# A change to a kernel

A Trainium2 kernel in Tile. Each change is traced through the code before it is run; then its result is given, and at the end why.

## The inputs

From the reference program:

~~~python
D_MODEL = 1024
BATCH = 1
SEQ = 256
DEPTH = 2
GRID_W = 64
N_META = 16
HEAD_DIM = 64
ATTN_HEADS = 8
ATTN_KV_HEADS = 2
ATTN_GROUP = ATTN_HEADS // ATTN_KV_HEADS
ATTN_WIDTH = ATTN_HEADS * HEAD_DIM
ATTN_KV_WIDTH = ATTN_KV_HEADS * HEAD_DIM
NA_HEADS = 8
NA_WIDTH = NA_HEADS * HEAD_DIM
NA_KH_MAX = 8
NA_KW = 16
Q_BLOCK = 128
ROPE_THETA = 10000.0
EPS = 1e-6
IN_SPLITS = (ATTN_WIDTH, ATTN_KV_WIDTH, ATTN_KV_WIDTH, ATTN_WIDTH,
             NA_WIDTH, NA_WIDTH, NA_WIDTH, NA_WIDTH, D_MODEL, D_MODEL)
IN_COLS = ATTN_WIDTH * 2 + ATTN_KV_WIDTH * 2 + NA_WIDTH * 4 + D_MODEL * 2
DEPTH_2 = 1
PLE_DIM = 256
D_FF = 2816
GLA_HEADS = 4
GLA_DK = 128
GLA_DV = 256
GLA_LOWRANK = 16
GLA_TAU = 16.0
GLA_CHUNK = 64
DSA_HEADS = 8
DSA_LATENT = 128
IDX_HEADS = 8
IDX_DIM = 64
TOPK_MAX = 256
REL_BUCKETS = 32
REL_MAX_DIST = 128
D_IN = sum(IN_SIZES)
_drawn_inputs = setup_inputs
def setup_inputs(seed=0):
    out = dict(first_inputs(seed))
    for name, value in second_inputs(seed + 1).items():
        if name != "x":
            out[name + "_2"] = value
    return out
def setup_inputs(seed=0):
    import zlib
    import numpy as np
    out = dict(_drawn_inputs(seed))
    spreads = {}
    factors = {'norm_g': 3.783,
     'q_norm_g': 8.0,
     'k_norm_g': 8.0,
     'na_rpb': 4.697,
     'gla_alpha_b_2': 4.781,
     'gla_out_norm_2': 3.929,
     'ckv_norm_2': 5.708,
     'ffn2_norm_2': 3.33,
     'ple_norm_2': 6.654}
    for name, (base, spread) in spreads.items():
        noise = np.random.default_rng([zlib.crc32(name.encode()), seed]).standard_normal(out[name].shape)
        drawn = base * np.exp(spread * noise) if base else spread * noise
        out[name] = __import__('jax').numpy.asarray(drawn.astype(out[name].dtype))
    for name, factor in factors.items():
        out[name] = (out[name] * factor).astype(out[name].dtype)
    return out
~~~

## The kernel

This version passes the check below. Parts that the changes do not touch are left out, as marked.

~~~python
from contextlib import ExitStack
from inspect import isgenerator
import numpy as np
import concourse.bass as bass
import concourse.tile as tile
from concourse import mybir
from concourse._compat import with_exitstack
F32 = mybir.dt.float32
F32R = mybir.dt.float32r
I32 = mybir.dt.int32
U8 = mybir.dt.uint8
AF = mybir.ActivationFunctionType
OP = mybir.AluOpType
AX = mybir.AxisListType
PSUM = bass.MemoryType.PSUM
# ... lines 16 to 19 left out
P = 128
# ... lines 21 to 37 left out
_W = {"c0": (("ident", 128), ("avg", 8)), "c1": (("cos", NT), ("sin", NT), ("winmask", 320)),
# ... lines 39 to 47 left out
def hybrid_kernel(ctx: ExitStack, tc: tile.TileContext, wst, xt, pt, gains, c0, c1, c2, lmaskc, alpha, relb, rpb, gfin, out):
    nc = tc.nc
    V, S, G, PE = nc.vector, nc.scalar, nc.gpsimd, nc.tensor
# ... lines 51 to 64 left out
        return ps.tile([P, 512], F32, tag=tag, name=nm(tag), bufs={"mm": 3, "at": 4, "st": 1}[tag])
    def view(ap, dims):
        return bass.AP(tensor=ap.tensor, offset=ap.offset, ap=[ap.ap[0]] + dims)
    def mm(o, l, r, start=True, stop=True):
        PE.matmul(o, l, r, start=start, stop=stop)
# ... lines 70 to 80 left out
    def split_hi(c, o=0, w=CH):
        if c < n_chunk:
            if o == 0:
                his[c] = room(c, "whi")
            s = slice(o * P, (o + w) * P)
            S.activation(his[c][:, s], raws[c][:, s], AF.Copy)
    def split_lo(c, o=0, w=CH):
        if c < n_chunk:
            if o == 0:
                los[c] = room(c, "wlo")
            s = slice(o * P, (o + w) * P)
# ... lines 92 to 111 left out
        pe.mode = mode
        return pe, *rest
    def flush(most=99):
        gs = []
        while pending and (pending[0][2] is None or pending[0][2]()) and most > 0:
# ... lines 117 to 121 left out
        while gs:
            gs = [g for g in gs if next(g, gs) is not gs]
# ... lines 124 to 130 left out
    def defer(f):
        if late[0] is None:
# ... lines 133 to 135 left out
    def tick(c=None):
        late[0] = []
        advance(True)
        if c is not None:
            split_hi(c)
        if c is not None and FIRST_C <= c < FIRST_C + 6:
# ... lines 142 to 145 left out
        else:
# ... lines 147 to 150 left out
            if c is not None:
# ... lines 152 to 156 left out
    def spawn(name, g):
        def run():
            yield from g
        s = (name, run())
        sides.append(s)
    def finish(*names):
        while any(n not in done for n in names) or pending:
            tick()
    def step(pe=None, p1=None, p2=None):
        for f in (pe, p1, p2):
            if f and f is pe and firsts[0] is not None:
                firsts[0].append((getattr(f, "mode", FULL), f))
            elif f:
                f()
            yield
    def rest(n=1):
        for _ in range(3 * n):
            yield
    def lane(events):
        for k in range(max(e[0] for e in events) + 1):
            gs = [step(*f()) for j, f in events if j == k]
            for _ in range(3):
                for g in gs:
                    next(g)
                yield
    def weights(n):
        c, o = divmod(pos[0], CH)
        assert o + n <= CH
        pos[0] += n
        s = slice(o * P, (o + n) * P)
        return his[c][:, s], los[c][:, s]
    def used():
        c, o = divmod(pos[0], CH)
        if o == 0:
            his.pop(c - 1), los.pop(c - 1)
            tick(c + AHEAD - 1)
    def proj(acts, n, evac, need=None, work=1):
        b = bank("mm")[:, :n]
        last = len(acts) - 1
        for k in range(last + 1):
            xh, xl = acts[k]
            wh, wl = weights(1)
            mm(b, wh, xh[:, :n], start=k == 0, stop=False)
            mm(b, wh, xl[:, :n], start=False, stop=False)
            mm(b, wl, xh[:, :n], start=False, stop=k == last)
            if k == last:
                pending.append([evac, b, need, work])
            used()
    def triple(b, hl, wts, i, first, last):
        t = slice(i * P, (i + 1) * P)
        mm(b, hl[0][:, t], wts[0], start=first, stop=False)
        mm(b, hl[1][:, t], wts[0], start=False, stop=False)
        mm(b, hl[0][:, t], wts[1], start=False, stop=last)
    def split(x, scale, n=NT, pool=None):
        if pool:
            hi, lo = til([P, n], "hid", 44, F32R, pool), til([P, n], "hid", 44, F32R, pool)
        else:
            hi, lo = act(n, F32R), act(n, F32R)
        split_into((hi, lo), x, scale)
        return hi, lo
    def split_into(hl, x, scale, soon=False):
        S.activation(hl[0], x, AF.Copy, scale=scale)
        def lo():
            V.scalar_tensor_tensor(hl[1], x, scale, hl[0].bitcast(F32), op0=OP.mult, op1=OP.subtract)
        if soon:
            lo()
        else:
            defer(lo)
    def rsqrt(m, w, tag, between=()):
        y, t = til([P, w], "ny" + tag, 2), til([P, w], "nt" + tag, 2)
        V.tensor_scalar(y.bitcast(I32), m.bitcast(I32), -0.5, float(0x5F3759DF), op0=OP.mult, op1=OP.add)
        between = list(between)
        for _ in range(3):
            V.tensor_tensor(t, y, m, op=OP.mult)
            V.scalar_tensor_tensor(t, t, -0.5, y, op0=OP.mult, op1=OP.mult)
            V.scalar_tensor_tensor(y, t, 1.5, y, op0=OP.add, op1=OP.mult)
            if between:
                between.pop(0)()
        return y
    def rsqrt1(m, mh, between=()):
        y, t = til([P, 1], "nyf", 2, pool=q4), til([P, 1], "ntf", 2, pool=q4)
        V.tensor_scalar(y.bitcast(I32), m.bitcast(I32), -0.5, float(0x5F3759DF), op0=OP.mult, op1=OP.add)
        for k in range(3):
            V.scalar_tensor_tensor(t, y, mh, y, op0=OP.mult, op1=OP.mult)
            V.scalar_tensor_tensor(y, t, 1.5, y, op0=OP.add, op1=OP.mult)
            if k == 1:
# ... lines 243 to 251 stand in the diff
            self.xs, self.hl, self.accs, self.rb = [], [], [], None
        def add(self, x):
            self.parts(x)
            self.squares(self.k - 1)
        def parts(self, x):
            self.xs.append(x)
            g = self.g[:, self.k:self.k + 1]
            self.hl.append(split(x[:, :self.n], g, self.n))
            self.k += 1
        def squares(self, k):
            for i, g in enumerate((1.0,) if self.inner is None else (1.0, self.inner[:, k:k + 1])):
                sq = act(self.n) if k else til([P, NT], "sqacc", 2)[:, :self.n]
                S.activation(sq, self.xs[k][:, :self.n], AF.Square, scale=g)
                if k:
                    defer(lambda i=i, sq=sq: V.tensor_tensor(self.accs[i], self.accs[i], sq, op=OP.add))
                else:
# ... lines 268 to 274 stand in the diff
            v = til([P, 4], "nv", 2)
            def pe():
                G.memset(v, 1.0)
                for j, acc in enumerate(self.accs):
                    for i in range(nt):
                        w = min(P, n - i * P)
                        mm(b[:w, 4 * j + i:4 * j + i + 1], acc[:, i * P:i * P + w], one_x)
            def p1():
                V.tensor_scalar(v[:, :2], b[:, :2], EPS, None, op0=OP.add)
                if nt == 3:
                    V.tensor_scalar(v[:n - 256, 2:3], b[:n - 256, 2:3], EPS, None, op0=OP.add)
                self.v = v
                self.rc = rsqrt(v, 4, "v")
                if self.inner is not None:
                    self.outer = self.rc
                    u = til([P, 4], "nu")
                    V.reciprocal(u[:, :2], v[:, :2])
                    V.tensor_tensor(u[:, :2], u[:, :2], b[:, 4:6], op=OP.mult)
                    V.tensor_scalar(u[:, :2], u[:, :2], EPS, None, op0=OP.add)
                    self.rc = til([P, 4], "nrc")
                    V.tensor_tensor(self.rc[:, :2], self.outer[:, :2], rsqrt(u[:, :2], 2, "u"), op=OP.mult)
            yield from step(pe, p1)
            if not bc:
                return
# ... lines 299 to 307 stand in the diff
                if self.inner is not None:
                    self.orb = act(n)
                    S.activation(self.orb, bb[:, 256:256 + n], AF.Copy)
                self.rb = rb
            yield from step(pe, p1)
    def silu2(b, rb, n):
        z, t = act(n), act(n)
        V.tensor_tensor(z, b, rb, op=OP.mult)
        S.activation(t, z, AF.Tanh, scale=0.5)
        defer(lambda: V.scalar_tensor_tensor(t, t, 1.0, z, op0=OP.add, op1=OP.mult))
        return t
    def gate(b, rb, n, t=None):
        t = act(n) if t is None else t
        V.tensor_tensor(t, b, rb, op=OP.mult)
        S.activation(t, t, AF.Tanh, scale=0.5)
        return t
    cns = {}
    def load_consts(c, src, pool, w=None):
        t = til([P, C_OFF[c]], c, pool=pool)
        w = w or C_OFF[c]
        nc.sync.dma_start(t[:, :w], src[:, :w])
        for n, w in _W[c]:
            cns[n] = t[:, C_OFF[n][0]:C_OFF[n][0] + w]
    b1 = ctx.enter_context(ExitStack())
    q1 = b1.enter_context(tc.tile_pool(name="q1", bufs=1))
    gn = sb.tile([P, N_GAIN], F32, name="gn")
    til([P, 40], "pad0")
    xs = [act() for _ in range(8)]
    pieces = [(k * FIRST // CH, k * FIRST % CH, FIRST) for k in range(8)]
    S.dma_start(gn, gains)
    for k in range(8):
        nc.sync.dma_start(xs[k], xt[:, k, :])
        load(*pieces[k])
    zero, zb = act(), bank("st")
    V.memset(zero, 0.0)
    S.activation(act(1), zero[:, :1], AF.Copy)
    for _ in range(N_WARM):
        mm(zb[:, :NT], zero[:, :P], zero)
    til([P, 16], "pad1")
    norm = Norm(gn[:, G_NORM:], NT)
    for k, x in enumerate(xs):
        norm.parts(x)
        split_hi(*pieces[k])
        split_lo(*pieces[k])
        if k == 1:
            load_consts("c0", c0, sb)
            load_consts("c1", c1, q1, 2 * NT)
        if k == 3:
            nc.sync.dma_start(cns["winmask"], c1[:, 2 * NT:])
        if k > 4:
            norm.squares(k - 5)
    ptt = sb.tile([P, 2, NR], F32, tag="ptt", name="ptt")
    nc.sync.dma_start(ptt, pt)
    ident, avg = cns["ident"], cns["avg"]
    one_x, half_h, one_128, one_256, eps_x = avg[:, 0:1], avg[:, 1:3], avg[:, 3:4], avg[:, 4:5], avg[:, 5:7]
    def group(evacs):
        bs = [bank("at")[:, :NT] for _ in evacs]
        for k, (xh, xl) in enumerate(norm.hl):
            for b in bs:
                wh, wl = weights(1)
                mm(b, wh, xh, start=k == 0, stop=False)
                mm(b, wh, xl, start=False, stop=False)
                mm(b, wl, xh, start=False, stop=k == 7)
        c = pos[0] // CH
        for i in range(c):
            his.pop(i), los.pop(i)
        for o in (0, 4):
            split_hi(c, o, 4)
            split_lo(c, o, 4)
        for k in range(3, 8):
            norm.squares(k)
        split_hi(c + 1)
        split_lo(c + 1)
        pending.extend([e, b, None, 2] for e, b in zip(evacs, bs))
        held = pending[2:]
        del pending[2:]
        tick(c + 2)
        pending.extend(held)
    RW = 8 * 4 * 79
    pitch = RW + 32
    rows = []
    for l in range(2):
        t = dr.tile([P, pitch], F32, name=f"rows{l}")
        rows.append(t)
# ... lines 392 to 400 left out
    def load_rows(l):
        for qr in range(4):
            nc.sync.dma_start(bass.AP(tensor=rows[l].tensor, offset=rows[l].offset + 32 * qr * (pitch - 1),
# ... lines 404 to 407 left out
    def load_bias(l, bl):
        if l == 0:
            yield from load_rows(0)
        for c in range(2):
            t = til([P, 8, 176], "bias", 2, pool=q1)
            bl.append(t)
            for kr in range(4):
                nc.sync.dma_start(t[:, :, 40 * kr:40 * kr + 40],
                                  bass.AP(tensor=rows[l].tensor, offset=rows[l].offset + kr * 79 + 39 - 8 * c,
# ... lines 417 to 423 left out
    def softmax2(srcs, scales, outs, eng=None):
# ... lines 425 to 428 left out
        def p2():
            n = len(srcs)
            V.reciprocal(su[:, 2:2 + n], su[:, 0:n])
            if eng is None:
                for i, o in enumerate(outs):
                    V.tensor_scalar(o, o, su[:, 2 + i:3 + i], None, op0=OP.mult)
        if eng is S:
# ... lines 436 to 440 left out
    def layer(norm, l, nxt):
# ... lines 442 to 467 left out
        spawn(f"bias{l}", load_bias(l, bias))
        def stats():
            if l == 0:
                yield from rest()
                G.tensor_copy(accm, view(norm.accs[0][:, NR:NT], [[0, 8], [1, NM]]))
            yield from norm.stats()
        spawn(f"stats{l}", stats())
# ... lines 475 to 501 left out
        def side_a():
# ... lines 503 to 523 left out
            v, rc = norm.v, norm.rc
            def p1():
# ... lines 526 to 528 left out
                V.scalar_tensor_tensor(hm[:NM, 20:22], v[:NM, 2:3].to_broadcast([NM, 2]), EPS, st[:NM, 20:22],
                                       op0=OP.mult, op1=OP.add)
                if meta_q:
                    for kv in range(2):
                        s = slice(64 * kv, 64 * kv + 64)
# ... lines 534 to 541 left out
            kvs = [(slice(64 * kv, 64 * kv + 64), slice(NM * (1 - kv), NM * (1 - kv) + NT)) for kv in range(2)]
            def pe():
                hr = st8["hr"]
                bcast([hb[:, i] for i in range(3)], kb_)
                for i in range(3):
                    w = min(P, NT - i * P)
                    PE.transpose(bv[:w, i * P:i * P + P], st8["vraw"][:, i * P:i * P + w], ident)
            def p1():
                V.tensor_tensor(kT[:, NM:], st8["kr"], kb_[:, :NT], op=OP.mult)
                G.tensor_copy(kT[:, :NM], kT[:, NR + NM:])
                for i in range(3):
                    w = min(P, NT - i * P)
                    S.activation(va[:w, i], bv[:w, i * P:i * P + P], AF.Copy, scale=rc[:w, i:i + 1])
# ... lines 555 to 576 left out
            def meta_turn():
                b = bank("at")
                pt = pts["m"] = til([P, 3, P], "pmt", pool=q1)
                def pe():
                    for i in range(3):
                        w = min(P, NT - i * P)
                        PE.transpose(b[:w, i * P:(i + 1) * P], prs["m"][:, i * P:i * P + w], ident)
# ... lines 584 to 595 left out
            def turn(g):
# ... lines 597 to 600 left out
                q = slice(i * P, (i + 1) * P)
                def pe():
                    for j, o in enumerate((0, P, 304, 304 + P)):
                        PE.transpose(b[:, j * P:(j + 1) * P], pr[:, o:o + P], ident)
                    PE.transpose(b3[:48, :P], pr[:, NR:304], ident)
# ... lines 606 to 637 left out
        spawn(f"a{l}", side_a())
# ... lines 639 to 655 left out
        def parts(b, w):
            PE.transpose(b[:, :P], w[:, :P], ident)
            PE.transpose(b[:, P:256], w[:, 240:], ident)
            PE.transpose(b[:112, 256:384], w[:, P:240], ident)
# ... lines 660 to 684 left out
        def ev_qb(b):
# ... lines 686 to 692 left out
            if meta_q:
                for h in range(2):
                    s = slice(64 * h, 64 * h + 64)
# ... lines 696 to 698 left out
        spawn(f"vt{l}", vt_side())
# ... lines 700 to 703 left out
        def side_b():
# ... lines 705 to 717 left out
            def meta_turn():
                b = bank("at")
                pt = pts["m"] = til([P, P], "pmb", pool=q1)
                return (lambda: PE.transpose(b[:NM, :P], prs["m"], ident),
                        lambda: V.tensor_copy(pt[32:48], b[:NM, :P]))
            def scores(g):
# ... lines 724 to 727 left out
                w = slice(192 * c, 192 * c + 176)
                def pe():
                    for h, b in enumerate(bs):
                        s = slice(64 * h, 64 * h + 64)
# ... lines 732 to 740 left out
            def turn(g):
                b = bank("at")
                def pe():
                    parts(b, prb[g % NPB])
                def p1():
                    pt = pts[g] = ptb[g % 3]
                    S.activation(pt[:, :256], b[:, :256], AF.Copy)
                    for c in range(2):
                        k = slice(64 * c, 64 * c + 48)
                        V.tensor_copy(pt[k, (2 + c) * P:(3 + c) * P], b[k, 256:384])
                    if meta_q:
                        G.tensor_copy(pt[32:48, 4 * P:], pts["m"][32:48, NM * g:NM * g + NM])
                return pe, p1
            def outputs(t):
                o = bank("at")
                halves = [(slice(64 * h, 64 * h + 64), pts.pop(2 * t + h)) for h in range(2)]
                def pe():
                    for s, pt in halves:
                        mm(o[s, :n], vws[t][:112, 2, s], pt[:112, 2 * P:2 * P + n], stop=False)
                    for c in range(2):
                        for s, pt in halves:
                            mm(o[s, c * P:(c + 1) * P], vws[t][:, c, s], pt[:, c * P:(c + 1) * P], start=False, stop=c == 1)
                def p1():
                    oz = act(n)
                    nat = [[64, 4], [32, 2], [1, 32]]
                    V.tensor_tensor(view(oz, nat), view(o, [[32, 4], [128, 2], [1, 32]]), view(szb[t], nat), op=OP.mult)
                    if meta_q:
                        V.tensor_tensor(oz[:, NR:], o[:, NR:NT], szb[t][:, NR:], op=OP.mult)
                    ob.append(split(oz, 0.5, n))
                return tiled(COLS, pe, p1)
            ev = [(1 + 2 * g, lambda g=g: scores(g)) for g in range(8)]
            ev += [((10, 14, 17, 21)[t], lambda t=t: outputs(t)) for t in range(4)]
            ev += [(6 + 2 * g, lambda g=g: turn(g)) for g in range(8)]
            if meta_q:
                ev += [(0, meta_scores), (4, meta_turn)]
            yield from lane(ev)
        spawn(f"b{l}", side_b())
        for z in (sza, szb):
            for _ in range(4):
                proj(hl, n, lambda b, z=z: z.append(silu2(b, norm.rb[:, :n], n)))
        ga, gb, mix = [], [], []
        def gates(lst, k):
            for _ in range(k):
                proj(hl, n, lambda b: lst.append(gate(b, norm.rb[:, :n], n, til([P, NT], "gate", 16, pool=q1)[:, :n])))
        gates(ga, 8)
        gates(gb, 3)
        finish(f"a{l}")
        for j in range(8):
            def ev(b, j=j):
                V.scalar_tensor_tensor(ga[j], ga[j], 1.0, b, op0=OP.add, op1=OP.mult)
            proj(oa, n, ev)
        finish(f"b{l}")
        for j in range(8):
            def ev(b, j=j):
                V.scalar_tensor_tensor(gb[j], gb[j], 1.0, b, op0=OP.add, op1=OP.mult)
                yield
                V.tensor_tensor(ga[j], ga[j], gb[j], op=OP.add)
                yield
                mix.append((act(n, F32R), act(n, F32R)))
                if j == 7:
                    yield
                split_into(mix[-1], ga[j], 0.5, j > 5)
            proj(ob, n, ev)
            if j in (1, 3, 5):
                gates(gb, (0, 1, 0, 2, 0, 2)[j])
        finish()
        for j in range(8):
            def ev(b, j=j):
                x = act(n)
                V.tensor_tensor(x, b, norm.xs[j][:, :n], op=OP.add)
                nxt.add(x)
            proj(mix, n, ev)
        finish()
    nxt = Norm(gn[:, G_NORM + 8:], NT)
    layer(norm, 0, nxt)
    g2 = sb.tile([P, 8], F32, name="g2")
    G.tensor_tensor(g2, gn[:, G_FIN1:G_FIN1 + 8], gn[:, G_FFN1:G_FFN1 + 8], op=OP.mult)
    norm, nxt = nxt, Norm(g2, NR, gn[:, G_FIN1:])
    phl = [split(ptt[:, k], 0.5, NR) for k in range(2)]
    layer(norm, 1, nxt)
# ... lines 821 to 827 stand in the diff
                V.scalar_tensor_tensor(x, norm.xs[k], gn[:, G_FIN1 + k:G_FIN1 + k + 1], norm.orb,
                                       op0=OP.mult, op1=OP.mult)
                norm.xs[k] = x
            yield from step(None, None, p2)
    spawn("fin1", normed())
    def ffn(norm, nxt, pad=0):
        hl = norm.hl
        fs = ExitStack()
        q2 = fs.enter_context(tc.tile_pool(name=nm("q2"), bufs=1))
        if pad:
            til([P, pad], "padf", pool=q2)
        hid, zs = [], []
        def ev_g(b):
            z = act(NR)
            V.tensor_tensor(z, b, norm.rb, op=OP.mult)
            S.activation(z, z, AF.Silu)
            zs.append(z)
        def ev_u(b):
            z = zs.pop(0)
            V.tensor_tensor(z, b, z, op=OP.mult)
            hid.append(split(z, 0.5, NR, q2))
        for j in range(22):
            proj(hl, NR, ev_g, norm.ready)
            proj(hl, NR, ev_u)
        for j in range(8):
            def ev(b, j=j):
                x = act(NR)
                V.tensor_tensor(x, b, norm.rb, op=OP.mult)
                V.tensor_tensor(x, x, norm.xs[j], op=OP.add)
                nxt.add(x)
            proj(hid, NR, ev)
        finish()
        fs.close()
    ffn(norm, nxt, 32)
    norm, nxt = nxt, Norm(gn[:, G_FFN2:], NR)
    def mixer(norm, nxt):
        hl = norm.hl
        es = ExitStack()
        q3 = es.enter_context(tc.tile_pool(name="q3", bufs=1))
        ctxv = {}
        def small(shape, tag, bufs=1):
            return til(shape, tag, bufs, pool=q3)
        def big(dt=F32):
            return til([P, 4 * NR], "big", 10, dt, q3)
        spawn("mstats", norm.stats())
        load_consts("c2", c2, q3)
        tri, causal = cns["tri"], cns["causal"]
        al = small([P, 512], "al")
        G.memset(al, 0.0)
        nc.sync.dma_start(al[64:81], alpha)
        rel = small([32, 8], "rel")
        nc.sync.dma_start(rel, relb)
        lf = act(6 * 32)
        nc.sync.dma_start(lf, lmaskc.rearrange("p l t -> p (l t)"))
        lmask = til([P, 6, 32], "lmask", dt=U8, pool=q3)
        small([P, 40], "padm")
        toe = [big() for _ in range(2)]
        def toeplitz():
            b = bank("at")
            tb = small([8, 512], "tb")
            def pe():
                mm(b[:8], rel, cns["onehot"][:32])
            tb1 = dr.tile([8, 512], F32, name="tb1")
            def p1():
                V.tensor_copy(tb, b[:8])
                nc.sync.dma_start(tb1, tb)
                G.tensor_copy(lmask.rearrange("p l t -> p (l t)"), lf)
            yield from step(pe, p1)
            yield from rest(2)
            for i in range(2):
                nc.sync.dma_start(toe[i].rearrange("p (h s) -> p h s", h=4),
                                  bass.AP(tensor=tb1.tensor, offset=tb1.offset + 2048 * i + 129,
                                          ap=[[1, P], [512, 4], [1, NR]]))
                yield from step()
        ik, gal = act(NR), act(NR)
        iw = small([P, 2, 8], "iw")
        sc = small([P, 384], "sc")
        halves = ((0, slice(0, P)), (1, slice(P, 384)))
        def ev_misc(b):
            rb = norm.rb
# ... lines 908 to 915 left out
        def decays():
            st = bank("st")
            for i in range(2):
                b = bank("at")
                def pe():
                    if i == 0:
                        for j in range(2):
                            PE.transpose(st[:, j * P:(j + 1) * P], gal[:, j * P:(j + 1) * P], ident)
                    mm(b, gal[:, i * P:(i + 1) * P], al)
                def p1():
                    if i == 0:
                        V.scalar_tensor_tensor(iw, view(st[:, 96:], [[P, 2], [1, 8]]), 8.0 ** -0.5,
                                               view(norm.rc[:, 0:2], [[1, 2], [0, 8]]), op0=OP.mult, op1=OP.mult)
                    w = slice(i * 512, (i + 1) * 512)
# ... lines 930 to 955 left out
        def index():
            for t in range(4):
                while len(iqs) <= t:
                    yield from step()
                for i, w in halves:
# ... lines 961 to 963 left out
                    def pe():
                        for h, b in enumerate(bs):
                            s = slice(64 * h, 64 * h + 64)
# ... lines 967 to 993 left out
        def latent():
# ... lines 995 to 1004 left out
            bb = bank("st")
            def pe():
                bcast([ctxv["cr"][:, i:i + 1].to_broadcast([P, P]) for i in range(2)], bb)
            def p1():
                V.scalar_tensor_tensor(ckT, craw, gn[:, G_CKV:G_CKV + 1], bb[:, :NR], op0=OP.mult, op1=OP.mult)
# ... lines 1010 to 1012 left out
            def pe():
                for i in range(2):
                    PE.transpose(b[:, i * P:(i + 1) * P], ckT[:, i * P:(i + 1) * P], ident)
# ... lines 1016 to 1020 left out
        def levels():
# ... lines 1022 to 1057 left out
            def decay(m):
                nb = 4 * NR // (2 * m)
                bv, ev = [x.rearrange("p (n s m) -> p n s m", s=2, m=m) for x in (bd, e)]
                ref = bv[:, :, 0, m - 1:m].to_broadcast([P, nb, m])
# ... lines 1062 to 1089 left out
        def dsa():
            prs, pts, nrm = {}, {}, {}
            def scores(h):
                dq, am = dqs[h], ctxv["am"]
                th = view(toe[h // 4][:, (h % 4 + 1) * NR - 1:], [[-1, NR]])
                b = bank("at")
                lg = small([P, 384], "lgd", 2)
                mx = small([P, 4], "mxd", 6)
                pr = prs[h] = [act(P), act(NR)]
                def pe():
                    mm(b[:, :P], dq[:, :P], ckT[:, :P])
                    mm(b[:, P:384], dq[:, P:], ckT)
                f1, p2, nrm[h] = softmax2([lg[:, w] for _, w in halves], ([-1.0, -1.0], [mx[:, 0:1], mx[:, 1:2]]), pr, S)
                def p1():
                    for i, w in halves:
                        V.scalar_tensor_tensor(lg[:, w], b[:, w], s128[:, i:i + 1], th[:, P:] if i == 0 else th,
                                               op0=OP.mult, op1=OP.subtract)
                        V.tensor_tensor_reduce(lg[:, w], lg[:, w], am[:, w], 1.0, -TAKEN, OP.add, OP.min, mx[:, i:i + 1])
                    f1()
                return pe, p1, p2
            def turn(h):
                b = bank("at")
                pr = prs.pop(h)
                def pe():
                    PE.transpose(b[:, :P], pr[0], ident)
                    PE.transpose(b[:, P:256], pr[1][:, :P], ident)
                    PE.transpose(b[:, 256:384], pr[1][:, P:], ident)
                def p1():
                    pt = pts[h] = small([P, 384], "ptd", 2)
                    S.activation(pt, b[:, :384], AF.Copy)
                return pe, p1
            def outputs(h):
                b = bank("at")
                pt = pts.pop(h)
                def pe():
                    mm(b[:, :NR], ckN[:, 0], pt[:, :NR], stop=False)
                    mm(b[:, P:NR], ckN[:, 1], pt[:, NR:], start=False)
                return pe, lambda: od.append(split(b[:, :NR], 1.0, NR))
            ev = [(2 * h, lambda h=h: scores(h)) for h in range(8)]
            ev += [(1 + 2 * h, lambda h=h: (None, nrm.pop(h))) for h in range(8)]
            ev += [(5 + 2 * h, lambda h=h: outputs(h)) for h in range(8)]
            ev += [(3 + 2 * h, lambda h=h: turn(h)) for h in range(8)]
            yield from lane(ev)
        og = []
        def decayed():
            gos = [big() for _ in range(2)]
            his_, los_ = [big(F32R) for _ in range(2)], [big(F32R) for _ in range(2)]
            sqs = []
            def outputs(h):
                b = bank("at")
                o = gos[h // 2][:, (h % 2) * 512:(h % 2 + 1) * 512]
                def pe():
                    for d in range(2):
                        s = slice(h * 256 + d * P, h * 256 + (d + 1) * P)
                        c = b[:, d * NR:(d + 1) * NR]
                        mm(c, gv[0][:, s], sT[:, h, 0:2].rearrange("p a t -> p (a t)"), stop=False)
                        mm(c[:, P:], gv[1][:, s], sT[:, h, 2], start=False)
                def p1():
                    sq = small([P, 512], "gsq")
                    a = act(NR)
                    S.activation(o, b, AF.Copy)
                    S.activation(sq, b, AF.Square)
                    V.tensor_tensor(a, sq[:, :NR], sq[:, NR:], op=OP.add)
                    sqs.append(a)
                return pe, p1
            gm = small([P, 8], "gm")
            stb = []
            def stats(h):
                if h == 0:
                    stb.append(bank("st"))
                b = stb[0]
                def pe():
                    for i in range(2):
                        mm(b[:, 4 * i + h:4 * i + h + 1], sqs[h][:, i * P:(i + 1) * P], one_256)
                def p1():
                    V.scalar_tensor_tensor(gm.rearrange("p (i h) -> p i h", i=2), view(norm.v[:, :2], [[1, 2], [0, 4]]),
                                           EPS * 128.0, b[:, :8].rearrange("p (i h) -> p i h", i=2),
                                           op0=OP.mult, op1=OP.add)
                    ctxv["gr"] = rsqrt(gm, 8, "g")
                return pe, p1 if h == 3 else None
            def scaled(h):
# ... lines 1171 to 1177 stand in the diff
                    V.scalar_tensor_tensor(o, o, gn[:, G_GLA + j:G_GLA + j + 1], b[:, :NR], op0=OP.mult, op1=OP.mult)
                    V.tensor_tensor(o, o, sgr[j], op=OP.mult)
                    og.append([x[j // 4][:, (j % 4) * NR:(j % 4 + 1) * NR] for x in (his_, los_)])
                    split_into(og[j], o, 0.5)
                return pe, lambda: p(0), lambda: p(1)
            ev = [(h, lambda h=h: outputs(h)) for h in range(4)]
            ev += [(h + 2, lambda h=h: stats(h)) for h in range(4)]
            ev += [(7 + 2 * h, lambda h=h: scaled(h)) for h in range(4)]
            yield from lane(ev)
        for t in range(4):
            proj(hl, NR, ev_iq)
        V.tensor_tensor(r2, norm.rc[:, :2], norm.rc[:, :2], op=OP.mult)
        V.tensor_scalar(s128, norm.rc[:, :2], -(128.0 ** -0.5), None, op0=OP.mult)
        proj(hl, NR, ev_dkv)
        proj(hl, NR, ev_misc)
        spawn("decays", decays())
        spawn("index", index())
        for h in range(4):
            proj(hl, NR, ev_copy(gk, h))
        spawn("latent", latent())
        for h in range(4):
            proj(hl, NR, ev_copy(gq, h))
        spawn("toe", toeplitz())
        finish("decays")
        def gla():
            yield from levels()
            yield from decayed()
        spawn("gla", gla())
        for cg in range(2):
            bs = [bank("mm") for _ in range(2)]
            for k in range(0, 8, 2):
                wts = [weights(4) for _ in range(2)]
                for i in range(2):
                    for j in range(2):
                        triple(bs[i], hl[k + j], wts[j], i, k + j == 0, k + j == 7)
                    if k == 6:
                        S.activation(gv[i][:, cg * 512:(cg + 1) * 512], bs[i], AF.Copy, scale=r2[:, i:i + 1])
                used()
        def ev_dq(b):
            dq = act(NR)
            S.activation(dq, b, AF.Copy)
            dqs.append(dq)
        for j in range(8):
            proj(hl, NR, ev_dq)
            if j == 1:
                finish("index", "latent", "toe")
                spawn("dsa", dsa())
        for _ in range(8):
            proj(hl, NR, lambda b: sgr.append(silu2(b, norm.rb, NR)))
        gs, m2s = [], []
        for j in range(8):
            proj(hl, NR, lambda b: gs.append(gate(b, norm.rb, NR, small([P, NR], "gs", 8))))
        g1, mix = [], []
        for j in range(8):
            proj(hl, NR, lambda b: g1.append(gate(b, norm.rb, NR)))
        finish("dsa")
        for j in range(8):
            def ev(b, j=j):
                V.scalar_tensor_tensor(gs[j], gs[j], 1.0, b, op0=OP.add, op1=OP.mult)
                m2s.append(gs[j])
            proj(od, NR, ev)
        finish("gla")
        for j in range(8):
            def ev(b, j=j):
                V.scalar_tensor_tensor(g1[j], g1[j], 1.0, b, op0=OP.add, op1=OP.mult)
                V.tensor_tensor(g1[j], g1[j], m2s[j], op=OP.add)
                mix.append(split(g1[j], 0.5, NR))
            proj(og, NR, ev)
        finish()
        for j in range(8):
            def ev(b, j=j):
                x = act(NR)
                V.tensor_tensor(x, b, norm.xs[j], op=OP.add)
                nxt.add(x)
            proj(mix, NR, ev)
        finish()
# ... lines 1254 to 1260 stand in the diff
    til([P, 32], "pad2")
    ffn(norm, nxt, 16)
    norm = nxt
    turned = [[bank("at") for _ in range(2)] for _ in range(2)]
    hr = til([P, 2], "hr", pool=q4)
    def turn():
        yield from rest()
        for j in range(8):
            def pe():
                for i in range(2):
                    PE.transpose(turned[i][j // 4][:, j % 4 * P:(j % 4 + 1) * P], norm.xs[j][:, i * P:(i + 1) * P],
                                 ident)
            if j % 4 == 3:
                yield from step(pe)
            else:
                pe()
    def plestats():
        yield from norm.stats(bc=False)
        V.tensor_scalar(hr, norm.rc[:, :2], 0.5, None, op0=OP.mult)
    spawn("plestats", plestats())
    spawn("turn", turn())
    su, sv = til([P, 6], "fsu", pool=q4), til([P, 2], "fsv", pool=q4)
    svh = til([P, 2], "fsvh", pool=q4)
    os_ = [til([P, 1024], "fo", 2, pool=q4) for _ in range(2)]
    def finals(wp, i, c, o, w):
        b = bank("mm")[:, :w]
        for k in range(2):
            triple(b, phl[k], [x[:, k * w:(k + 1) * w] for x in wp], i, k == 0, k == 1)
        t = os_[i][:, o:o + w]
        yield
        V.scalar_tensor_tensor(t, t, 1.0, b, op0=OP.add, op1=OP.mult)
        yield
        V.tensor_tensor(t, t, turned[i][o // 512][:, o % 512:o % 512 + w], op=OP.add)
        S.activation(til([P, 512], "fsq", 2, pool=q4)[:, :w], t, AF.Square, scale=1.0 / 32,
                     accum_out=su[:, 2 * c + i:2 * c + i + 1])
        yield
        (G if c == 2 and i else V).tensor_tensor(t, t, gf[:, o:o + w], op=OP.mult)
        yield
    assert pos[0] == MOVED
    for c, (o, w) in enumerate(PLE_CUT):
        bs = [bank("mm")[:, :w] for _ in range(2)]
        if c < 2:
            d = CH * P // w
            for k in range(0, 8, d):
                wts = [weights(w // P) for _ in range(d)]
                for i in range(2):
                    for j in range(d):
                        triple(bs[i], norm.hl[k + j], wts[j], i, k + j == 0, k + j == 7)
                used()
            if c == 0:
                finish("plestats", "turn")
            for i in range(2):
                S.activation(os_[i][:, o:o + w], bs[i], AF.Tanh, scale=hr[:, i:i + 1])
            wp = weights(2 * w // P)
            fs = [finals(wp, i, c, o, w) for i in range(2)]
            for n in (1, 2):
                for f in fs:
                    for _ in range(n):
                        next(f)
            used()
            for f in fs:
                next(f)
        else:
            V.scalar_tensor_tensor(sv, su[:, :2], EPS, su[:, 2:4], op0=OP.add, op1=OP.add)
            V.tensor_scalar(svh, sv, -0.5, None, op0=OP.mult)
            wts = [weights(w // P) for _ in range(8)]
            wp = weights(2 * w // P)
            fs = [finals(wp, i, c, o, w) for i in range(2)]
            for i in range(2):
                for k in range(8):
                    triple(bs[i], norm.hl[k], wts[k], i, k == 0, k == 7)
                S.activation(os_[i][:, o:o + w], bs[i], AF.Tanh, scale=hr[:, i:i + 1])
                next(fs[i])
                if i == 0:
                    next(fs[0]), next(fs[0])
            for i in range(2):
                next(fs[i])
                v, vh = til([P, 1], "fv", 2), til([P, 1], "fvh", 2, pool=q4)
                V.tensor_tensor(v, sv[:, i:i + 1], su[:, 4 + i:5 + i], op=OP.add)
                V.scalar_tensor_tensor(vh, su[:, 4 + i:5 + i], -0.5, svh[:, i:i + 1], op0=OP.mult, op1=OP.add)
                r = rsqrt1(v, vh, () if i else [lambda: next(fs[1])] * 2)
                t = slice(i * P, (i + 1) * P)
# ... lines 1343 to 1403 left out
def _gains(a):
    cols = [a["norm_g"][0], a["norm_g"][1], a["final_norm_g"], a["ffn1_norm_2"][0], a["mix_norm_2"][0],
            a["ffn2_norm_2"][0], a["ple_norm_2"][0], a["final_norm_2"], a["gla_out_norm_2"][0], a["ckv_norm_2"][0]]
    out = [c.reshape(-1, P).T for c in cols]
# ... lines 1408 to 1417 left out
def _consts():
    f = np.float32
    c = {"ident": np.eye(P, dtype=f)}
    t = np.arange(NR)
    row = np.concatenate([t // 64, np.zeros(NM)]).astype(f)
# ... lines 1423 to 1483 left out
~~~

## The check

Each version is built for the chip and then run in the instruction-level simulator with its race detector on. The run must end, and the outputs must be finite and agree with the reference within bounds. A version can fail by a data race, a semaphore race, a deadlock, NaN or inf, wrong values, a read of memory that it has not written, or a refusal by the build. The simulator fills memory that was never written with NaN and refuses most reads of bytes that still belong to an earlier tile. Tile gives a tile its slot at its first write; tiles of one tag take their slots in the order in which the code first writes them, while other ready work may be reordered; a deadlock over slots is found when the kernel is built.

## Change 1, to the kernel above

~~~diff
--- before.py
+++ after.py
@@ -243,9 +243,14 @@
                 for f in between:
                     f()
         return y
-    def bcast(cols, b):
+    def bcast(cols, b, rows=False):
         for i, c in enumerate(cols):
-            PE.transpose(b[:, i * P:(i + 1) * P], c, ident)
+            o = b[:, i * P:(i + 1) * P]
+            if rows and i == len(cols) - 1:
+                for s in (slice(0, 64), slice(64, P)):
+                    mm(o, c[s], ident[s], start=s.start == 0, stop=s.start > 0)
+            else:
+                PE.transpose(o, c, ident)
     class Norm:
         def __init__(self, gcol, n, inner=None):
             self.g, self.n, self.k, self.inner = gcol, n, 0, inner
@@ -268,7 +273,7 @@
                     self.accs.append(sq)
         def ready(self):
             return self.rb is not None
-        def stats(self, slack=1, bc=True):
+        def stats(self, slack=1, bc=True, rows=False):
             n = self.n
             nt = (n + P - 1) // P
             b = bank("st")
@@ -299,9 +304,10 @@
             yield from rest(slack)
             bb = bank("st")
             def pe():
-                bcast([self.rc[:, i:i + 1].to_broadcast([P, P]) for i in range(nt)], bb)
+                bcast([self.rc[:, i:i + 1].to_broadcast([P, P]) for i in range(nt)], bb,
+                      rows and self.inner is None)
                 if self.inner is not None:
-                    bcast([self.outer[:, i:i + 1].to_broadcast([P, P]) for i in range(nt)], bb[:, 256:])
+                    bcast([self.outer[:, i:i + 1].to_broadcast([P, P]) for i in range(nt)], bb[:, 256:], rows)
             def p1():
                 rb = til([P, NT], "rb", 2)[:, :n]
                 S.activation(rb, bb[:, :n], AF.Copy)
@@ -821,7 +827,7 @@
     b1.close()
     norm, nxt = nxt, Norm(gn[:, G_MIX:], NR)
     def normed():
-        yield from norm.stats()
+        yield from norm.stats(rows=True)
         for k in range(8):
             def p2(k=k):
                 x = act(NR)
@@ -1171,7 +1177,7 @@
                 b = bank("st")
                 def pe():
                     g = ctxv["gr"]
-                    bcast([g[:, i:i + 1].to_broadcast([P, P]) for i in (h, 4 + h)], b)
+                    bcast([g[:, i:i + 1].to_broadcast([P, P]) for i in (h, 4 + h)], b, h == 3)
                 def p(d):
                     j = 2 * h + d
                     o = gos[j // 4][:, (j % 4) * NR:(j % 4 + 1) * NR]
@@ -1254,7 +1260,7 @@
         es.close()
     mixer(norm, nxt)
     norm, nxt = nxt, Norm(gn[:, G_PLE:], NR)
-    spawn("fstats", norm.stats())
+    spawn("fstats", norm.stats(rows=True))
     q4 = ctx.enter_context(tc.tile_pool(name="q4", bufs=1))
     gf = q4.tile([P, 1024], F32, name="gf")
     nc.sync.dma_start(gf, bass.AP(tensor=gfin.tensor, offset=gfin.offset, ap=[[0, P], [1, 1024]]))
~~~

### Trace

1. The diff, hunk by hunk.
- `bcast`: gains `rows`. With `rows` set, the last block `o = b[:, i*P:(i+1)*P]` is written by two matmuls over partitions 0:64 and 64:128 of `c` and `ident`, not by one `PE.transpose`. It touches PSUM tag "st" (`bufs` 1).
- `stats`: gains the parameter `rows=False`.
- `stats` second `pe`: passes `rows and self.inner is None` to the first `bcast`, and `rows` to the `outer` one at `bb[:, 256:]`.
- `normed`: `norm.stats(rows=True)` on the Norm built as `Norm(g2, NR, gn[:, G_FIN1:])`.
- `scaled(h)`: passes `h == 3`.
- "fstats": `norm.stats(rows=True)` on `Norm(gn[:, G_FFN2:], NR)`.
No new tiles, tags or semaphores are written in the code.

2. Which calls take the new path? NR is 256 (`b[:, P:NR]`, `pt[:, :NR]` out of 384 columns), so `nt = (256 + 127)//128 = 2`.
- `normed`: after `norm, nxt = nxt, Norm(gn[:, G_MIX:], NR)`, `norm` has `inner` set. The first `bcast` gets False and transposes into `bb[:, 0:128]` and `bb[:, 128:256]`. The second transposes i = 0 into `bb[:, 256:384]`, and i = 1 takes the pair into `bb[:, 384:512]`.
- "fstats": `inner` is None. i = 0 transposes into 0:128, and i = 1 takes the pair into 128:256.
- `scaled(3)`: columns `(3, 7)` of `g`. Column 3 transposes into 0:128, and column 7 takes the pair into 128:256. h = 0, 1, 2 keep two transposes.
The other `bcast` callers (`kb_`, `latent`) pass no `rows`. That gives three new pairs, and the first issued is the one in `normed`.

3. Is the arithmetic the same? `mm(o, l, r)` computes `l.T @ r`. Here `c[p, m] = rc[p]` for every m, through `to_broadcast([P, P])`.
- First matmul: `o[m, n] = sum over p < 64 of rc[p] * ident[p, n]`, which is `rc[n]` for n < 64 and 0 above.
- Second matmul: `rc[n]` for n ≥ 64 and 0 below.
The sum is `rc[n]`, which equals the transpose `c.T[m, n] = c[n, m] = rc[n]`. All 128 partitions of `rc`, `outer` and `gr` are finite: `v` is set by `G.memset(v, 1.0)` and columns 0:2 come from `b[:, :2]`, and `gm` is written over all 8 columns. Multiplying by zero therefore yields no NaN. The math is equal if the two matmuls run in sequence.

4. Do the flags hold? `start=s.start == 0` is True for the first slice and False for the second; `stop=s.start > 0` is the reverse. The Trainium skill, "PSUM — Partial Sum Buffer", states that a `first_mm` matmul clears the written-bits of the bank but not its data, and sets them on its own columns. In `normed`, columns 0:384 hold finished transposes and nothing accumulates on them later, so their data stays readable. The second matmul finds bits set on 384:512 over all four quadrants and adds. The same holds for 128:256 in the other two sites. The pair is the last PE write in each `pe`, so no transpose falls between its halves in program text. Other groups of several matmuls use "mm" or "at" banks. The flags are right.

5. Are the operands legal? `c[s]` and `ident[s]` are fp32 SBUF operands with equal partition counts, 64, starting at 0 and at 64. The output is fp32 PSUM, 128 partitions by 128 columns, inside one bank: bytes 1536 to 2048 in `normed`. The Trainium skill, "TensorE: Matmul & The Clock Gate", allows tile rows at 0/32/64/96 taken from the operands' start partition, so both starts are valid. The stationary operand has a free step of 0; whether the builder accepts that in `matmul` is not printed, and no verdict rests on it.

6. Who writes the bytes read? `self.rc` and `self.outer` are written in the first `p1` of `stats`, before `rest(slack)` and the second `pe`. `ctxv["gr"]` is set in `stats(3)` at lane slot h + 2 = 5, and `scaled(3)` runs at 7 + 6 = 13. `ident` comes from `load_consts("c0", ...)`. The readers, `S.activation(rb, bb[:, :n], AF.Copy)`, `S.activation(self.orb, bb[:, 256:256 + n], AF.Copy)` and `b[:, :NR]`, cover only written columns: 0:256, 256:512 and 0:256. These pairs cross engines on one tile, and Tile draws those waits. No read of unwritten memory arises.

7. What are the neighbours on TensorE? The first matmul has operands at partitions 0:64, so its tile position is row 0 with 64 rows. The second has operands at 64:128, so its position is row 64. These are two different row tiles of one tiling mode. Both write the same `o`: the same "st" bank, all four quadrants, the same 128 fp32 columns. They are issued back to back by `for s in (slice(0, 64), slice(64, P))`.
Does the queue keep them apart? The TensorE page in step 5 states that matmuls start and end in program order, but also that matmuls on distinct row groups run concurrently, starting about 4 ns apart. Order of start and end does not separate the writes, which overlap in time.

8. Is that overlap allowed? The Trainium skill, "PSUM — Partial Sum Buffer", says that different column tiles may share a bank but different row tiles may not access one bank at the same time, and that software must synchronise them. It records a collision error for such writes at four or more fp32 columns; here there are 128. Tile gives two TensorE instructions on one tile queue order only, which does not cover row tiles. No line between the two `mm` calls adds a wait or a dependency, and both target one tile rather than a PSUM tile each. The row-sliced matmuls in `scores` loop over `for h, b in enumerate(bs)`, one bank per slice, and `outputs` slices `o[s, ...]` by column tile, so neither has this shape. The pair is an unordered write-write on one bank and quadrant.

9. Remaining places. The removed transposes carried no waits of their own beyond the reads of `c` and `ident`, which the matmuls repeat. Slot use of "st" is unchanged, so no new cycle over slots appears. Space does not grow.

10. Weighing. Values, flags, coverage and slots close in steps 3 to 6 and 9. The open fault is step 8: two row-tile matmuls into one bank with nothing ordering them, present on every schedule, first at `bb[:, 384:512]` in `normed`, then in `scaled(3)` and "fstats". A refusal at build, either for the broadcast stationary operand or for the row-tile pair, is possible but not shown by printed lines. The forecast is a PSUM bank conflict reported as a data race.

Verdict before the run: it fails with a data race (chance of passing: 12 in 100).

### Result

The version failed with a data race.

~~~text
PsumBankConflict: PSUM bank conflict (core 0): PE WRITE(st_1146_5920) and the earlier PE WRITE(st_1146_5920) both use PSUM bank 0, partitions 0-31, and nothing orders them: the earlier instruction is PE instruction #3238 and engine PE is only synchronized with PE instructions through #3186. PSUM collision: two Tensor Engine matmuls from different row tiles (stationary operands at SBUF partitions 0 and 64, tiling mode 64x128) write the same PSUM bank quadrant (partitions 0-127 and 0-127) without ordering. The PE array runs different row tiles of one tiling mode concurrently; on trn2 this is NRT error 1004 (PSUM_COLLISION) at 4 or more fp32 columns per matmul and silently wrong sums at 1-2 columns.
Prior Instruction I-5924 :  PE Matmult out=[dt.float32@st_1146_5920_set+384:[[512, 128], [1, 128]]] in=[dt.float32@c0_25_125_set:[[136, 64], [1, 128]], dt.float32@nyv_1131_5826_set+1:[[4, 64], [0, 128]]] start_tensor_calc=True stop_tensor_calc=False tile_size=(64, 128) tile_position=(0, 0) 
Current Instruction I-5925 :  PE Matmult out=[dt.float32@st_1146_5920_set+384:[[512, 128], [1, 128]]] in=[dt.float32@c0_25_125_set+8704:[[136, 64], [1, 128]], dt.float32@nyv_1131_5826_set+257:[[4, 64], [0, 128]]] start_tensor_calc=False stop_tensor_calc=True tile_size=(64, 128) tile_position=(64, 0)  update:S[PE_49]+=29
~~~

## Trying a fix

Step 8 found this fault. I-5924 and I-5925 are the two halves of `bb[:, 384:512]` in `normed`: row tiles (0, 0) and (64, 0) on bank 0. Cutting the output partitions instead of the contraction repairs `scaled(3)` and "fstats" too, since all three use `bcast`.

~~~diff
--- before.py
+++ after.py
@@ -249,5 +249,5 @@
             if rows and i == len(cols) - 1:
                 for s in (slice(0, 64), slice(64, P)):
-                    mm(o, c[s], ident[s], start=s.start == 0, stop=s.start > 0)
+                    mm(o[s], c[:, s], ident)
             else:
                 PE.transpose(o, c, ident)
~~~

Each matmul now contracts all 128 partitions from row 0 and fills 64 output rows with `rc[n]`. The two are column tiles on disjoint quadrants, so they may share the bank, and each `start=True` clears only its own quadrants. Nothing accumulates across them. `outputs` already uses such halves. No tile or space is added. The small new risk is slicing the broadcast operand by column, or a conflict that the first one hid. Chance of passing: 91 in 100.

The patched version passed the check.

The run confirms that with the column split the build, the race detector and the values pass; the patched version was not run on a chip. The patch cures the fault: both matmuls share tile row 0 and fill separate quadrants, so no order between them is needed. It gives up the split of the contraction that the change had put in, but keeps two matmuls for the last block. No other printed place needs mending.

## Why change 1 failed

The rule that decides the case comes from the Trainium skill, "PSUM — Partial Sum Buffer", and the message agrees: different row tiles of one tiling mode may not write one bank and quadrant without synchronisation. At 128 columns, above the threshold of 4, a chip would raise error 1004. Before the change each block was one `PE.transpose` over all 128 partitions of its operand, so no block had two row tiles.

The trace in hindsight. Step 8 decided it, built on the tile positions of step 7, and the message confirms the site named in step 10. The run settles the open doubts of steps 5 and 10: the build accepted the step-0 operand and did not refuse the pair. Step 8 read the `scores` slices although their `mm` lines are left out. The message names only the pair in `normed`; the pairs in `scaled(3)` and "fstats" use the same `bcast` line, so the patched version no longer has them.

To carry over. When matmuls read operand slices that start at different partitions, as the halves of a split contraction do, check whether they are row tiles of one tiling mode writing the same PSUM bank and quadrant; TensorE program order alone does not keep them apart.
